# A change to a kernel

A Trainium2 kernel in raw Bass. Each change is traced through the code before it is run; then its result is given, and at the end why.

## The inputs

From the reference program:

~~~python
D_MODEL = 1024
BATCH = 1
SEQ = 512
DEPTH = 2
DEC_BATCH = 8
DEC_SEQ = 1
PAST_LEN = 4096
PAGE_SIZE = 128
N_AB = (DEPTH + 1) // 2
N_C = DEPTH // 2
EPS = 1e-6
D_A = D_MODEL // 2
CONV_W = 31
H_B = 4
D_BV = D_MODEL // 2
D_BK = D_BV // 2
DK_B = D_BK // H_B
DV_B = D_BV // H_B
GATE_RANK = 16
GATE_TAU = 16.0
GLA_CHUNK = 64
D_IN_AB = 2 * D_A + 2 * D_BK + 2 * D_BV + GATE_RANK
H_C = 16
D_NOPE = 64
D_ROPE = 32
D_V = 64
R_Q = 384
R_KV = 256
D_IN_C = R_Q + R_KV + D_ROPE
ROPE_BASE = 10000.0
MLA_SCALE = (D_NOPE + D_ROPE) ** -0.5
Q_BLOCK = 128
H_P = 8
N_KEYS = 128
N_EXPERTS = N_KEYS * N_KEYS
D_KEY = 256
D_HALF = D_KEY // 2
TOPK = 16
PEER_BLOCK = 128
kernel_name = 'hybrid_conv_gla_mla_peer_step'
~~~

The reference program's inputs, by name, type and shape:

~~~text
x_prompt: float32 [1, 512, 1024]
x_sample: float32 [8, 1, 1024]
cache_ckv: float32 [1, 320, 128, 256]
cache_kpe: float32 [1, 320, 128, 32]
state_conv: float32 [1, 8, 30, 512]
state_gla: float32 [1, 8, 4, 64, 128]
page_table: int32 [8, 32]
ab_norm: float32 [1, 1024]
ab_w_in: float32 [1, 1024, 2576]
conv_w: float32 [1, 31, 512]
conv_b: float32 [1, 512]
conv_ln_g: float32 [1, 512]
conv_ln_b: float32 [1, 512]
gla_w_gate: float32 [1, 16, 256]
gla_b_gate: float32 [1, 256]
gla_head_g: float32 [1, 128]
ab_w_out: float32 [1, 1024, 1024]
c_norm: float32 [1, 1024]
c_w_in: float32 [1, 1024, 672]
c_q_norm: float32 [1, 384]
c_kv_norm: float32 [1, 256]
c_w_q_b: float32 [1, 384, 1536]
c_w_uk: float32 [1, 256, 16, 64]
c_w_uv: float32 [1, 256, 16, 64]
c_w_out: float32 [1, 1024, 1024]
ffn_norm: float32 [2, 1024]
peer_w_q: float32 [2, 1024, 2048]
peer_keys: float32 [2, 8, 2, 128, 128]
peer_u: float32 [2, 16384, 1024]
peer_v: float32 [2, 16384, 1024]
final_norm: float32 [1024]
~~~

## The kernel

This version passes the check below. Parts that the changes do not touch are left out, as marked.

~~~python
from contextlib import ExitStack
import itertools
import numpy as np
import concourse.bass as bass
from concourse import mybir
F32 = mybir.dt.float32
I32 = mybir.dt.int32
U32 = mybir.dt.uint32
ALU = mybir.AluOpType
ACT = mybir.ActivationFunctionType
AX = mybir.AxisListType
D_MODEL, SEQ, DEC_BATCH, PAST_LEN, PAGE = 1024, 512, 8, 4096, 128
# ... lines 13 to 16 left out
H_C, D_NOPE, D_ROPE, D_V, R_Q, R_KV = 16, 64, 32, 64, 384, 256
# ... lines 18 to 48 left out
def even_layer(nc, w, out, ident, x_sb):
    with ExitStack() as ctx:
        def sb(name, shape, dt=F32):
            return ctx.enter_context(nc.sbuf_tensor("a_" + name, shape, dt))
# ... lines 53 to 160 left out
        def _(sp):
            sp.dma_start(x_sb[:, 0, :], w["x_prompt"][0, 0:128, :]).then_inc(x_in[0], 16)
            sp.dma_start(ident[:], w["ident"]).then_inc(ident_in, 16)
# ... lines 164 to 228 left out
        def _(act):
# ... lines 230 to 268 left out
            def rows_out(t):
                bank = ps[3 - t % 2]
                act.wait_ge(row_ps, t + 1)
                nc.scalar.copy(v[:, t, :], bank[:, 0:512]).then_inc(row_act, 1)
# ... lines 273 to 280 left out
            def bT_out(t):
                act.wait_ge(bT_ps, t + 1)
                nc.scalar.copy(xT[:, 4:8, cols_of(t)], ps[3][:, 512 * (t % 2):512 * (t % 2) + 512].rearrange("p (c n) -> p c n", c=4)).then_inc(bT_ready, 1)
            act.wait_ge(chan_ps, 1)
            nc.scalar.copy(halves(glow[:]), pair(ps[0])).then_inc(chan_act, 1)
            act.wait_ge(chan_ps, 2)
            nc.scalar.copy(halves(kT[:, 0, 0:TOK]), pair(ps[1])).then_inc(chan_act, 1)
# ... lines 288 to 294 left out
            nc.scalar.copy(halves(kT[:, 1, 0:TOK]), pair(ps[0])).then_inc(chan_act, 1)
# ... lines 296 to 320 left out
            nc.scalar.copy(qk_cols(0, 2), ps[0][:, :].rearrange("p (a n) -> p a n", a=2)).then_inc(kdt_ready, 1)
            nc.scalar.copy(k_rows[:], ps[1][:, 0:DK_B]).then_inc(krow_ready, 1)
# ... lines 323 to 326 left out
            nc.scalar.copy(v_smp[:], ps[3][:, 0:128]).then_inc(smp_v, 1)
# ... lines 328 to 336 left out
            nc.scalar.copy(u_rows[:], ps[2][0:PAD, 0:512]).then_inc(tail_ready, 1)
            nc.scalar.copy(us_rows[:], ps[2][0:DEC_BATCH, 512:1024]).then_inc(tail_ready, 1)
# ... lines 339 to 344 left out
            nc.scalar.copy(xT[:, 4:8, SEQ:PADDED], ps[3][:, 512:640].rearrange("p (c n) -> p c n", c=4)).then_inc(bT_ready, 1)
# ... lines 346 to 356 left out
            for j in range(4):
                nc.scalar.copy(y_smp[:, 256 * j:256 * j + 256], ps[0][32 * j:32 * j + DEC_BATCH, 0:256]).then_inc(ys_ready, 1)
        @block.vector
        def _(dve):
# ... lines 361 to 539 left out
            step(nc.vector.tensor_reduce(conv[:, :, SEQ:TOK], ubuf[:], AX.X, ALU.add))
# ... lines 541 to 563 left out
        def _(pe):
            pe.wait_ge(ident_in, 16)
            def turn_rows(t):
# ... lines 567 to 570 left out
                for k in range(KC):
                    last = nc.tensor.transpose(ps[2 + t % 2][:, 128 * k:128 * k + n], xs[0:n, t % 2, 128 * k:128 * k + 128], ident[0:n, 0:n])
# ... lines 573 to 653 left out
            def turn_keys():
                pe.wait_ge(kD_ready, 1)
                pe.wait_ge(lev_used, 15)
                for c in range(NT):
                    for g in range(2):
                        nc.tensor.transpose(ps[0][:, 256 * c + 128 * g:256 * c + 128 * g + 128], kD[:, g, 128 * c:128 * c + 128], ident[:])
                pe.wait_ge(lev_used, 16)
                for h in range(H_B):
                    rows = slice(64 * (h % 2), 64 * (h % 2) + 64)
                    last = nc.tensor.matmul(ps[1][32 * h:32 * h + 32, 0:DK_B], kT[rows, h // 2, SEQ:PADDED], ident[rows, rows], start=True, stop=True)
# ... lines 664 to 684 left out
            def b_transposed(t):
# ... lines 686 to 691 left out
                for c in range(4):
                    at = 512 * (t % 2) + 128 * c
                    last = nc.tensor.transpose(ps[3][:, at:at + 128], b_rows[:, t % 2, 128 * c:128 * c + 128], ident[:])
                last.then_inc(bT_ps, 1)
            def last_rows():
                pe.wait_ge(u_ready, 4)
                pe.wait_ge(row_act, 2 * NT)
                for c in range(4):
                    nc.tensor.transpose(ps[2][0:PAD, 128 * c:128 * c + 128], u[:, c, SEQ:SEQ + PAD], ident[:])
                    last = nc.tensor.transpose(ps[2][0:DEC_BATCH, 512 + 128 * c:512 + 128 * c + 128], u[:, c, PAD + SEQ:PAD + TOK], ident[:])
# ... lines 702 to 724 left out
            def sample_turned():
                pe.wait_ge(smp_b, 1)
                nc.tensor.transpose(ps[3][:, 512:640], b_smp[:], ident[:]).then_inc(bT_ps, 1)
# ... lines 728 to 840 left out
def peer_layer(nc, w, layer, ident, x_sb, out=None):
    with ExitStack() as ctx:
        def sb(name, shape, dt=F32):
            return ctx.enter_context(nc.sbuf_tensor(f"p{layer}_{name}", shape, dt))
        def psum(name, shape):
            return ctx.enter_context(nc.psum_tensor(f"p{layer}_{name}", shape, F32))
# ... lines 847 to 899 left out
        turn = psum("turn", [128, D_MODEL])
# ... lines 901 to 973 left out
        def _(act):
# ... lines 975 to 983 left out
            def xT_out(t):
                act.wait_ge(xT_ps, t + 1)
                nc.scalar.copy(xT[:], turn[:, :].rearrange("p (k n) -> p k n", k=KC)).then_inc(xT_ready, 1)
# ... lines 987 to 991 left out
            def smp_xT_out():
                act.wait_ge(smp_xT_ps, 1)
                act.wait_ge(zeroed, 2)
                src = turn[:, :].rearrange("p (k n) -> p k n", k=KC)[:, :, 0:DEC_BATCH]
                for u in range(2):
                    for twin in range(2):
                        at = DEC_BATCH * u + 16 * twin
                        nc.scalar.copy(xT_smp[:, u, :, at:at + DEC_BATCH], src).then_inc(smp_xT, 1)
            def smp_spread_out():
                act.wait_ge(smp_spread, 1)
                nc.scalar.copy(x_smp[:], turn[:, :]).then_inc(smp_full, 1)
            def q_out(i):
# ... lines 1004 to 1007 left out
                else:
                    nc.scalar.copy(q_rows[:], q_bank[:, 0:D_KEY]).then_inc(q_ready, 1)
            def qT_out(i, dst):
                act.wait_ge(qT_ps, i + 1)
                nc.scalar.copy(dst, q_bank[:, 256:512].rearrange("p (c n) -> p c n", c=2)).then_inc(qT_ready, 1)
            def s_out(m):
# ... lines 1014 to 1016 left out
                nc.scalar.copy(s[:].rearrange("p c n -> p (c n)"), s_bank[:, 0:256]).then_inc(s_ready, 1)
            def smp_s_out():
                act.wait_ge(smp_s_ps, 1)
                nc.scalar.copy(s_smp[:].rearrange("p c n -> p (c n)"), s_bank[:, 0:256]).then_inc(smp_s, 1)
# ... lines 1021 to 1025 left out
            def weigh(slot, gate, unit=ident, n=128):
# ... lines 1027 to 1117 left out
        def _(dve):
# ... lines 1119 to 1125 left out
            def first_tile():
# ... lines 1127 to 1130 left out
                nc.vector.tensor_tensor(xT[:], turn[:, :].rearrange("p (k n) -> p k n", k=KC), bc(gain_col[:].unsqueeze(2), [128, KC, 128]), ALU.mult).then_inc(xT_ready, 1)
# ... lines 1132 to 1173 left out
            def lookup_first(dst):
# ... lines 1175 to 1186 left out
                nc.vector.tensor_reduce(sel[:, :, at], hit[:, :, at, :], AX.X, ALU.add).then_inc(early, 1)
                dve.wait_ge(early, 5)
                nc.vector.scalar_tensor_tensor(out=dst[:, at], in0=sel[:, 0, at], scalar=float(N_KEYS), in1=sel[:, 1, at], op0=ALU.mult, op1=ALU.add).then_inc(routed_early, 1)
            def lookup_second(dst):
# ... lines 1191 to 1202 left out
                nc.vector.tensor_reduce(sel[:, :, at], hit[:, :, at, :], AX.X, ALU.add).then_inc(looked, 1)
                dve.wait_ge(looked, 4)
                nc.vector.scalar_tensor_tensor(out=dst[:, at], in0=sel[:, 0, at], scalar=float(N_KEYS), in1=sel[:, 1, at], op0=ALU.mult, op1=ALU.add).then_inc(routed, 1)
            def lookup(r, dst):
# ... lines 1207 to 1217 left out
                nc.vector.tensor_reduce(sel[:].rearrange("p c k -> p (c k)"), hit[:].rearrange("p c k j -> p (c k) j"), AX.X, ALU.add).then_inc(looked, 1)
# ... lines 1219 to 1329 left out
        def _(pe):
            def transpose_x(t):
# ... lines 1332 to 1337 left out
                for k in range(KC):
                    last = nc.tensor.transpose(turn[:, 128 * k:128 * k + 128], src[:, 128 * k:128 * k + 128], ident[:])
                last.then_inc(xT_ps, 1)
            def smp_transpose_x():
                pe.wait_ge(smp_x, 1)
                pe.wait_ge(xT_ready, SMP_NORM // H_P + 1)
                for k in range(KC):
                    last = nc.tensor.transpose(turn[:, 128 * k:128 * k + DEC_BATCH], x_smp[0:DEC_BATCH, 128 * k:128 * k + 128], ident[0:DEC_BATCH, 0:DEC_BATCH])
                last.then_inc(smp_xT_ps, 1)
            def smp_spread_x():
                pe.wait_ge(smp_xT, 4)
                for b in range(2):
                    last = nc.tensor.matmul(turn[:, 512 * b:512 * b + 512], spread[:], x_smp[0:DEC_BATCH, 512 * b:512 * b + 512], start=True, stop=True)
# ... lines 1351 to 1367 left out
            def transpose_q(i):
                pe.wait_ge(q_ready, i + 1)
                for c in range(2):
                    last = nc.tensor.transpose(q_bank[:, 256 + 128 * c:256 + 128 * c + 128], q_rows[:, 128 * c:128 * c + 128], ident[:])
# ... lines 1372 to 1443 left out
def latent_projections(nc, w, out, ident, x_sb, smp):
    with ExitStack() as ctx:
        def sb(name, shape, dt=F32):
            return ctx.enter_context(nc.sbuf_tensor("c_" + name, shape, dt))
# ... lines 1448 to 1566 left out
        def _(act):
# ... lines 1568 to 1584 left out
            def latent_out(t):
                act.wait_ge(latT_ps, t + 1)
                lat, rope = ps[1][:, 512:768].rearrange("p (c n) -> p c n", c=2), ps[1][:, 768:896]
                if t == NT:
                    nc.scalar.copy(smp["ckvT"][:], lat[:, :, 0:DEC_BATCH])
                    nc.scalar.copy(smp["kpeT"][:], rope[0:32, 0:DEC_BATCH]).then_inc(rope_copied, 2)
                    return
                nc.scalar.copy(ckvT[:, :, cols_of(t)], lat).then_inc(ckvT_ready, 1)
                by_parity = kT.rearrange("p (a o) n -> p o a n", o=2)
                nc.scalar.copy(by_parity[64:128, 0, :, cols_of(t)], bc(rope[64:128].unsqueeze(1), [64, H_C // 2, 128])).then_inc(rope_copied, 1)
                nc.scalar.copy(by_parity[0:64, 1, :, cols_of(t)], bc(rope[0:64].unsqueeze(1), [64, H_C // 2, 128])).then_inc(rope_copied, 1)
            def v_out(t):
                act.wait_ge(v_ps, t + 1)
                nc.scalar.copy(v[:, t, :], ps[1][:, :]).then_inc(v_ready, 1)
            def k_out(g):
                act.wait_ge(k_ps, g + 1)
                nc.scalar.copy(kT[64:128, 4 * g + 1:4 * g + 4:2, :], k_at(g)[64:128, :].rearrange("p (a n) -> p a n", a=2)).then_inc(k_odd, 1)
# ... lines 1602 to 1607 left out
            def weights_out(i):
# ... lines 1609 to 1612 left out
                nc.scalar.copy(p_blocks(h, t), pT_at[i % 2][:, 0:128 * (t + 1)].rearrange("p (b n) -> p b n", n=128)).then_inc(pT_ready, 1)
# ... lines 1614 to 1639 left out
            nc.scalar.copy(smp["qn2"][:], bc(qs[:, :, 0:64].unsqueeze(2), [128, 4, 2, 64])).then_inc(qn_out, 1)
# ... lines 1641 to 1766 left out
        def _(pe):
            def turn_rows(t):
# ... lines 1769 to 1772 left out
                for k in range(KC):
                    last = nc.tensor.transpose(ps[3][:, 128 * k:128 * k + n], xs[0:n, t % 2, 128 * k:128 * k + 128], ident[0:n, 0:n])
# ... lines 1775 to 1786 left out
            def turn_latents(t):
# ... lines 1788 to 1791 left out
                for c in range(3):
                    nc.tensor.transpose(ps[1][:, 128 * c:128 * c + n], cq[0:n, t % 2, 128 * c:128 * c + 128], ident[0:n, 0:n])
                for c in range(2):
                    nc.tensor.transpose(ps[1][:, 512 + 128 * c:512 + 128 * c + n], ckv[0:n, t % 2, 128 * c:128 * c + 128], ident[0:n, 0:n])
                nc.tensor.transpose(ps[1][:, 768:768 + n], kz[0:n, t % 2].rearrange("p r d -> p (r d)"), ident[0:n, 0:n]).then_inc(latT_ps, 1)
# ... lines 1797 to 1852 left out
            def turn_weights(i):
# ... lines 1854 to 1856 left out
                for b in range(i % NT + 1):
                    last = nc.tensor.transpose(pT_at[i % 2][:, 128 * b:128 * b + 128], sm[:, i % 4, 128 * b:128 * b + 128], ident[:])
# ... lines 1859 to 1898 left out
            sample_queries()
            queries(1)
            scores(0)
            scores(1)
            scores(2)
            for i in range(NU):
                h, t = divmod(i, NT)
                if i + 3 < NU:
                    scores(i + 3)
                turn_weights(i)
                if t == 0 and h + 2 < H_C:
                    queries(h + 2)
                if t == 1 and h and h % 2 == 0:
                    weighted(h // 2 - 1)
            weighted(H_C // 2 - 1)
            pe.wait_ge(wout_in, 16)
            for t in range(NT):
                if t >= 2:
                    pe.wait_ge(y_used, t - 1)
                elif t == 0:
                    pe.wait_ge(max_ready, NU)
                for b in range(2):
                    for k in range(KC):
                        if b == 0 and t == 0 and k == KC - 1:
                            pe.wait_ge(o_used, H_C // 2)
                        last = nc.tensor.matmul(ps[t % 2][:, 512 * b:512 * b + 512], oT[:, k, cols_of(t)], w_out[:, k, 512 * b:512 * b + 512], start=(k == 0), stop=(k == KC - 1))
                last.then_inc(y_ps, 1)
def latent_sample(nc, w, ident, x_sb, smp):
    B, NQ = DEC_BATCH, 4
    BUFS, KEYS_8, PIECES = PAST_BUFS, PAST_PIECE, PAST_PIECES
    G = NP // NQ
    M = 2 * H_C
    KEYS = NQ * 128
    TURNS = G // 2 + 2
    HALF = G // 2
    with ExitStack() as ctx:
        def sb(name, shape, dt=F32):
            return ctx.enter_context(nc.sbuf_tensor("d_" + name, shape, dt))
        sem = signals(nc, ctx, "d_")
        w_up = sb("w_up", [128, 2 * H_C * D_V])
        w_ukT = w_up[:, :].rearrange("p (h r) -> p h r", h=H_C // 2)
        w_uv = w_up[:, :].rearrange("p (c n) -> p c n", c=2)
        four = smp["four"]
        fold = sb("fold", [128, 128])
        fold_h = sb("fold_h", [128, H_C])
        one = sb("one", [1, 1])
        past, past_in = smp["past"][:].rearrange("p (b g r) -> p b g r", b=BUFS, g=PIECES), smp["past_in"]
        def latent(b, slot, c=None):
            at, n = (R_KV * (slot % KEYS_8), R_KV) if c is None else (R_KV * (slot % KEYS_8) + 128 * c, 128)
            return past[:, b % BUFS, slot // KEYS_8, at:at + n]
        W_OUT_IN = (B - 3) % BUFS
        w_out = past[:, W_OUT_IN].rearrange("p s r -> p (s r)")[:, 0:KC * D_MODEL].rearrange("p (k n) -> p k n", k=KC)
        qnT = sb("qnT", [128, H_C // 2, B])
        qlT = sb("qlT", [128, 2, B, M])
        qpT = sb("qpT", [128, B, NQ, M])
        qp_self = sb("qp_self", [32, B, M])
        self_s = sb("self_s", [128, B, B])
        ckvT = sb("ckvT", [128, HALF, 2, KEYS])
        turned_c = sb("turned_c", [128, TURNED_BUFS, KEYS_8, R_KV + D_ROPE])
        kpeT = sb("kpeT", [128, HALF, 128])
        sc = sb("sc", [128, 2 * KEYS])
        self_e = sb("self_e", [128, 128])
        pT = sb("pT", [128, G, 128])
        self_pT = sb("self_pT", [128, M])
        m1 = sb("m1", [128, 2])
        mx = sb("mx", [1, M])
        nmx = sb("nmx", [1, 4, M])
        nbias = sb("nbias", [128, 1])
        sums = sb("sums", [128, 3])
        total = sb("total", [128, 1])
        inv = sb("inv", [128, 1])
        o_n = sb("o_n", [128, R_KV])
        olT = sb("olT", [128, 2, H_C, B])
        oT = sb("oT", [128, KC, B])
        y_row = sc[0:B, :]
        turn = [ctx.enter_context(nc.psum_tensor(f"d_turn{i}", [128, 1024], F32)) for i in range(2)]
        s_bank = ctx.enter_context(nc.psum_tensor("d_s", [128, 2 * KEYS], F32))
        m_bank = ctx.enter_context(nc.psum_tensor("d_m", [128, 512], F32))
        o_bank = ctx.enter_context(nc.psum_tensor("d_o", [128, 2 * R_KV], F32))
        m1_row, bias_col, total_cols = m_bank[0:1, 0:128], m_bank[:, 128:129], m_bank[:, 132:135]
# ... lines 1979 to 1984 stand in the diff
            piece = 2 * b + j // 2
            by_slot = turned_c[:, piece % TURNED_BUFS, :, 0:R_KV].rearrange("p g (c s q) -> p c s g q", c=2, s=KEYS_8)
            return by_slot[:, c, NQ * (j % 2):NQ * (j % 2) + NQ]
        def turned_rope(b, j):
            at = R_KV + 16 * (j % 2)
            return turned_c[:, (2 * b + j // 2) % TURNED_BUFS, :, at:at + 16]
        uk_in, fold_in, uv_in, wout_in, consts = sem("uk_in"), sem("fold_in"), sem("uv_in"), sem("wout_in"), sem("consts")
        qnT_ps, qnT_ready, ql_ps, ql_ready, qp_ps, qp_ready, self_ps, self_ready = (sem(n) for n in (
            "qnT_ps", "qnT_ready", "ql_ps", "ql_ready", "qp_ps", "qp_ready", "self_ps", "self_ready"))
        turn_ps, turn_act, turn_dve, s_ps = sem("turn_ps"), sem("turn_act"), sem("turn_dve"), sem("s_ps")
        max_ready, m1_ready, m1T_ps, mx_ready, nmx_ready, bias_ps, bias_ready, e_ready, self_e_ready = (sem(n) for n in (
            "max_ready", "m1_ready", "m1T_ps", "mx_ready", "nmx_ready", "bias_ps", "bias_ready", "e_ready", "self_e_ready"))
        self_turn_ps, self_pT_ready, total_ps, total_ready, inv_ready, o_ps, o_used, fold_ps, olT_ready = (sem(n) for n in (
            "self_turn_ps", "self_pT_ready", "total_ps", "total_ready", "inv_ready", "o_ps", "o_used", "fold_ps", "olT_ready"))
        oT_ps, oT_ready, y_ps, y_rows, y_used = sem("oT_ps"), sem("oT_ready"), sem("y_ps"), sem("y_rows"), sem("y_used")
        turned_in = [[sem(f"turned_in_{by}{i}") for i in range(TURNED_BUFS)] for by in ("sync", "pool")]
        block = ctx.enter_context(nc.Block())
        KPE, PT, LAST = 0, 5, 0
        GROUP_TURN = (1, 2, 3, 4)
        def turn_count(i, b, half):
            return (2 * HALF + 3) * b - 2 * (b > 0) + (1 + half * (b == B) if i == KPE else 2 * i + half)
        def turned(i, b, half=1):
            if i % 2 == 0:
                return turn_dve, 5 * b + (1 if i == KPE else i + half)
            return turn_act, 6 * b - 2 * (b > 0) + i + half
        def bank(i, half):
            return turn[i % 2][:, KEYS * half:KEYS * half + KEYS]
        def weights_use(b):
            return (PT, b + 1) if b + 1 < B else (LAST, B)
        def weights_turned(b):
            return turned(PT, b + 1) if b + 1 < B else turned(1, B)
        @block.sync
        def _(sp):
            sp.dma_start(w_ukT, w["w_ukT"]).then_inc(uk_in, 16)
            sp.dma_start(fold[:], w["fold"]).then_inc(fold_in, 16)
            sp.dma_start(fold_h[:], w["fold_h"]).then_inc(fold_in, 16)
            def load_turned(piece):
                starts = [nc.sync.value_load(smp["turned_ids"][0:1, at:at + 1], min_val=0, max_val=w["cache_turned"].shape[0] - 128)
                          for at in range(KEYS_8 * piece, KEYS_8 * piece + KEYS_8)]
                if piece >= TURNED_BUFS:
                    sp.wait_ge(s_ps, 2 * ((piece - TURNED_BUFS) // 2 + 1))
                for k, row in enumerate(starts):
                    sp.dma_start(turned_c[:, piece % TURNED_BUFS, k, :], w["cache_turned"][bass.ds(row, 128), :]).then_inc(turned_in[0][piece % TURNED_BUFS], 16)
            load_turned(0)
            load_turned(2)
            sp.wait_ge(ql_ps, 1)
            sp.dma_start(w_uv, w["c_w_uv"][0].rearrange("(k p) h n -> p k (h n)", p=128)).then_inc(uv_in, 16)
            for piece in range(4, 2 * B, 2):
                load_turned(piece)
            sp.wait_ge(o_ps, B - 2)
            sp.dma_start(w_out, w["c_w_out"][0].rearrange("(k p) n -> p k n", p=128)).then_inc(wout_in, 16)
        @block.gpsimd
        def _(pool):
            nc.gpsimd.memset(one[:], 1.0).then_inc(consts, 1)
            nc.gpsimd.memset(self_s[:], NEG_MASK).then_inc(consts, 1)
            nc.gpsimd.memset(self_e[:], 0.0).then_inc(consts, 1)
            def gather_turned(piece):
                if piece >= TURNED_BUFS:
                    pool.wait_ge(s_ps, 2 * ((piece - TURNED_BUFS) // 2 + 1))
                for k in range(KEYS_8):
                    at = KEYS_8 * piece + k
                    nc.gpsimd.indirect_dma_start(out=turned_c[:, piece % TURNED_BUFS, k, :], out_offset=None, in_=w["cache_turned"],
                                                 in_offset=bass.IndirectOffsetOnAxis(ap=smp["turned_ids"][:, at:at + 1], axis=0)
                                                 ).then_inc(turned_in[1][piece % TURNED_BUFS], 16)
            gather_turned(1)
            gather_turned(3)
            for b in range(1, B):
                if 2 * b + 3 < 2 * B:
                    gather_turned(2 * b + 3)
                if b + 2 < B:
                    pool.wait_ge(o_ps, b)
                    gather_past(nc, w, smp, b + 2)
        @block.scalar
        def _(act):
            act.wait_ge(qnT_ps, 1)
            for odd in range(2):
                rows = slice(64 * odd, 64 * odd + 64)
                nc.scalar.copy(qnT[rows].rearrange("p (i j) b -> p i j b", j=2),
                               turn[1][rows, 512:1024].rearrange("p (i j o n) -> p o i j n", i=4, j=2, o=2)[:, odd, :, :, 0:B]).then_inc(qnT_ready, 1)
            def latent_queries_out():
                act.wait_ge(ql_ps, 1)
                for twin in range(2):
                    for odd in range(2):
                        nc.scalar.copy(qlT[:, :, :, H_C * twin:H_C * twin + H_C].rearrange("p c b (a o) -> p o c a b", o=2)[:, odd],
                                       s_bank[:, 512 * odd:512 * odd + 128].rearrange("p (c a b) -> p c a b", c=2, a=8)).then_inc(ql_ready, 1)
                act.wait_ge(consts, 3)
            def page_out(b, g):
                for half in range(2):
                    act.wait_ge(turn_ps, turn_count(GROUP_TURN[g], b, half))
# ... lines 2074 to 2080 stand in the diff
                    act.wait_ge(self_turn_ps, b)
                    act.wait_ge(turn_ps, turn_count(*weights_use(b - 1), 1))
                for half in range(2):
                    at = slice(KEYS * half, KEYS * half + KEYS)
                    nc.scalar.activation(sc[:, at], s_bank[:, at], ACT.Exp, bias=nbias[:], scale=MLA_SCALE, accum_out=sums[:, half:half + 1]).then_inc(e_ready, 1)
                nc.scalar.activation(self_e[:, 0:B], self_s[:, b, :], ACT.Exp, bias=nbias[:], scale=MLA_SCALE, accum_out=sums[:, 2:3]).then_inc(self_e_ready, 1)
            def weights_out(b):
                for half in range(2):
                    act.wait_ge(turn_ps, turn_count(*weights_use(b), half))
                    nc.scalar.copy(pT[:, NQ * half:NQ * half + NQ, :].rearrange("p g n -> p (g n)"), bank(1, half)).then_inc(turn_act, 1)
                act.wait_ge(self_turn_ps, b + 1)
                nc.scalar.copy(self_pT[:], self_turned[:, 0:M]).then_inc(self_pT_ready, 1)
            for b in range(B):
                page_out(b, 0)
                if b == 0:
                    latent_queries_out()
                if b:
                    exps(b - 1)
                page_out(b, 2)
                if b:
                    weights_out(b - 1)
            exps(B - 1)
            weights_out(B - 1)
            act.wait_ge(oT_ps, 1)
            nc.scalar.copy(oT[:].rearrange("p k b -> p (k b)"), m_bank[:, 0:64]).then_inc(oT_ready, 1)
            act.wait_ge(y_ps, 1)
            for j in range(4):
                nc.scalar.copy(y_row[:, 256 * j:256 * j + 256], turn[0][32 * j:32 * j + B, 0:256]).then_inc(y_rows, 1)
        @block.vector
        def _(dve):
            dve.wait_ge(qp_ps, 1)
            src = turn[1][:, 0:512].rearrange("p (h n) -> p n h", h=H_C)[:, 0:B]
            for twin in range(2):
                at = slice(H_C * twin, H_C * twin + H_C)
                nc.vector.tensor_copy(qp_self[:, :, at], src[0:32]).then_inc(qp_ready, 1)
                nc.vector.tensor_tensor(qpT[:, :, :, at], bc(src.unsqueeze(2), [128, B, NQ, H_C]), bc(four[:].unsqueeze(1).unsqueeze(3), [128, B, NQ, H_C]), ALU.mult).then_inc(qp_ready, 1)
            def self_out():
                dve.wait_ge(consts, 3)
                dve.wait_ge(self_ps, 1)
                nc.vector.tensor_copy(self_s[0:M].rearrange("p a b -> p (a b)")[:, 0:B * B:B + 1], m_bank[0:M, 0:B]).then_inc(self_ready, 1)
                dve.wait_ge(self_ready, 1)
            def rope_out(b):
                dve.wait_ge(turn_ps, turn_count(KPE, b, 0))
                nc.vector.tensor_copy(kpeT[:].rearrange("p g n -> p (g n)"), bank(0, 0)).then_inc(turn_dve, 1)
            def page_out(b, g):
                for half in range(2):
                    dve.wait_ge(turn_ps, turn_count(GROUP_TURN[g], b, half))
                    nc.vector.tensor_copy(buf(g)[:, half, :], bank(0, half)).then_inc(turn_dve, 1)
            def partial_max(b):
                dve.wait_ge(s_ps, 2 * (b + 1))
                nc.vector.tensor_reduce(m1[:, 0:1], s_bank[:, :], AX.X, ALU.max).then_inc(max_ready, 1)
                dve.wait_ge(max_ready, b + 1)
                if b:
                    dve.wait_ge(m1T_ps, b)
# ... lines 2135 to 2141 stand in the diff
                nc.vector.tensor_scalar(nmx[:], bc(mx[:].unsqueeze(1), [1, 4, M]), -MLA_SCALE, None, ALU.mult).then_inc(nmx_ready, 1)
            def normed(b):
                dve.wait_ge(total_ps, b + 1)
                nc.vector.tensor_reduce(total[:], total_cols, AX.X, ALU.add).then_inc(total_ready, 1)
                dve.wait_ge(total_ready, b + 1)
                nc.vector.reciprocal(inv[:], total[:]).then_inc(inv_ready, 1)
                dve.wait_ge(inv_ready, b + 1)
                dve.wait_ge(o_ps, b + 1)
                if b:
                    dve.wait_ge(fold_ps, b)
                nc.vector.tensor_scalar(o_n[:], o_bank[:, 0:R_KV], inv[:], None, ALU.mult).then_inc(o_used, 1)
            def folded(b):
                dve.wait_ge(fold_ps, b + 1)
                nc.vector.tensor_copy(olT[:, :, :, b], fold_out.rearrange("p (c h) -> p c h", c=2)).then_inc(olT_ready, 1)
            for b in range(B):
                rope_out(b)
                if b >= 2:
                    folded(b - 2)
                if b:
                    largest(b - 1)
                page_out(b, 1)
                page_out(b, 3)
# ... lines 2164 to 2173 stand in the diff
                dve.wait_ge(y_rows, 2 * n + 2)
                at = slice(512 * n, 512 * n + 512)
                nc.vector.tensor_tensor(x_sb[0:B, NT, at], x_sb[0:B, NT, at], y_row[:, at], ALU.add).then_inc(y_used, 1)
        @block.tensor
        def _(pe):
            for i in range(4):
                last = nc.tensor.transpose(turn[1][:, 512 + 128 * i:512 + 128 * i + 128], smp["qn2"][:, i].rearrange("p o n -> p (o n)"), ident[:])
            last.then_inc(qnT_ps, 1)
            for i in range(4):
                last = nc.tensor.transpose(turn[1][:, 128 * i:128 * i + 128], smp["qp4"][:, i].rearrange("p r d -> p (r d)"), ident[:])
            last.then_inc(qp_ps, 1)
            def latent_queries():
                pe.wait_ge(uk_in, 16)
                for h in range(H_C):
                    rows = slice(64 * (h % 2), 64 * (h % 2) + 64)
                    for c in range(2):
                        at = 512 * (h % 2) + 64 * c + 8 * (h // 2)
                        last = nc.tensor.matmul(s_bank[:, at:at + 8], w_ukT[rows, h // 2, 128 * c:128 * c + 128], qnT[rows, h // 2, :], start=True, stop=True)
                last.then_inc(ql_ps, 1)
            def self_scores():
                pe.wait_ge(ql_ready, 4)
                for b in range(B):
                    dst = m_bank[0:M, b:b + 1]
                    for c in range(2):
                        nc.tensor.matmul(dst, qlT[:, c, b, :], smp["ckvT"][:, c, b:b + 1], start=(c == 0), stop=False)
                    last = nc.tensor.matmul(dst, qp_self[:, b, :], smp["kpeT"][:, b:b + 1], start=False, stop=True)
                last.then_inc(self_ps, 1)
            def turn_free(i, b, half):
                if i == KPE or i == 2 and half == 1:
                    if b:
                        pe.wait_ge(*turned(4, b - 1, half))
                elif i >= 2:
                    pe.wait_ge(*turned(i - 2, b, half))
                elif b:
                    pe.wait_ge(*turned(PT if b > 1 else 3, b - 1, half))
            def turn_rope(b):
                turn_free(KPE, b, 0)
                for g in range(NQ):
                    if g % 2 == 0:
                        pe.wait_ge(past_in[b % BUFS][g // 2], 16 * (b // BUFS + 1))
                    at = KEYS_8 * R_KV + 128 * (g % 2)
                    last = nc.tensor.transpose(turn[0][:, 128 * g:128 * g + 128], past[:, b % BUFS, g // 2, at:at + 128], ident[:])
                last.then_inc(turn_ps, 1)
            def turn_pages(b, g):
                i = GROUP_TURN[g]
                for c in range(2):
                    turn_free(i, b, c)
                    for a in range(NQ):
                        last = nc.tensor.transpose(turn[i % 2][:, KEYS * c + 128 * a:KEYS * c + 128 * a + 128], latent(b, NQ * g + a, c), ident[:])
                    last.then_inc(turn_ps, 1)
            def scores(b, half):
                if half == 0:
                    for g in range(4):
                        pe.wait_ge(*turned(GROUP_TURN[g], b))
                else:
                    for piece in (2 * b, 2 * b + 1):
                        pe.wait_ge(turned_in[piece % 2][piece % TURNED_BUFS], 16 * KEYS_8 * (piece // (2 * TURNED_BUFS) + 1))
                pe.wait_ge(*turned(KPE, b))
                if b:
                    pe.wait_ge(e_ready, 2 * b - 1 + half)
                for c in range(2):
                    for j in range(4):
                        dst = s_bank[group(j), KEYS * half:KEYS * half + KEYS]
                        if half == 0:
                            nc.tensor.matmul(dst, qlT[:, c, b, :], buf(j)[:, c, :], start=(c == 0), stop=False)
                        else:
                            nc.tensor.matmul(dst.rearrange("h (s g q) -> h s g q", s=NQ, g=KEYS_8), qlT[:, c, b, :], turned_slots(b, j, c), start=(c == 0), stop=False)
                for a in range(NQ):
                    for j in range(4):
                        at = KEYS * half + 128 * a
                        dst = s_bank[group(j), at:at + 128]
                        if half == 0:
                            last = nc.tensor.matmul(dst, qpT[:, b, a, :], kpeT[:, j, :], start=False, stop=(a == NQ - 1))
                        else:
                            last = nc.tensor.matmul(dst.rearrange("h (g q) -> h g q", g=KEYS_8), qpT[:, b, a, :], turned_rope(b, j), start=False, stop=(a == NQ - 1))
# ... lines 2249 to 2262 stand in the diff
                    turn_free(*((PT, b + 1) if b + 1 < B else (1, B)), half)
                    for q in range(NQ * half, NQ * half + NQ):
                        last = nc.tensor.transpose(turn[1][:, 128 * q:128 * q + 128], sc[:, 128 * q:128 * q + 128], ident[:])
                    last.then_inc(turn_ps, 1)
# ... lines 2267 to 2272 stand in the diff
                if b == 0:
                    pe.wait_ge(fold_in, 32)
                nc.tensor.matmul(total_cols, fold[:], sums[:], start=True, stop=True).then_inc(total_ps, 1)
            def weighted(b):
                for piece in range(2, PIECES):
                    pe.wait_ge(past_in[b % BUFS][piece], 16 * (b // BUFS + 1))
                pe.wait_ge(*weights_turned(b))
                pe.wait_ge(self_pT_ready, b + 1)
                if b:
                    pe.wait_ge(o_used, b)
                for q in range(G):
# ... lines 2284 to 2289 stand in the diff
            def fold_heads(b):
                pe.wait_ge(o_used, b + 1)
                if b:
                    pe.wait_ge(olT_ready, b)
                for c in range(2):
                    last = nc.tensor.matmul(fold_out[:, H_C * c:H_C * c + H_C], o_n[:, 128 * c:128 * c + 128], fold_h[:], start=True, stop=True)
                last.then_inc(fold_ps, 1)
            for b in range(B):
                turn_rope(b)
                if b == 0:
                    pe.wait_ge(qnT_ready, 2)
                    pe.wait_ge(qp_ready, 4)
                if b >= 2:
                    fold_heads(b - 2)
                turn_pages(b, 0)
                if b == 0:
                    latent_queries()
                if b == 1:
                    pe.wait_ge(self_ready, 1)
                    pe.wait_ge(consts, 3)
                if b:
                    turn_max(b - 1)
                turn_pages(b, 1)
                if b:
                    spread_max(b - 1)
                turn_pages(b, 2)
                if b == 0:
                    self_scores()
                turn_pages(b, 3)
                scores(b, 0)
                if b:
                    turn_weights(b - 1)
                scores(b, 1)
# ... lines 2323 to 2331 stand in the diff
            fold_heads(B - 1)
            pe.wait_ge(olT_ready, B)
            pe.wait_ge(uv_in, 16)
            for h in range(H_C):
                rows = slice(64 * (h % 2), 64 * (h % 2) + 64)
                for c in range(2):
                    last = nc.tensor.matmul(m_bank[rows, 8 * (h // 2):8 * (h // 2) + 8], w_uv[:, c, 64 * h:64 * h + 64], olT[:, c, h, :], start=(c == 0), stop=(c == 1))
            last.then_inc(oT_ps, 1)
            pe.wait_ge(oT_ready, 1)
            pe.wait_ge(wout_in, 16)
            for k in range(KC):
                for j in range(4):
                    last = nc.tensor.matmul(turn[0][32 * j:32 * j + B, 0:256], oT[:, k, :], w_out[:, k, 256 * j:256 * j + 256], start=(k == 0), stop=(k == KC - 1))
            last.then_inc(y_ps, 1)
PAST_BUFS, PAST_PIECE, PAST_PIECES = 3, 8, NP // 8
TURNED_BUFS = 3
ROW = PAST_PIECE * (R_KV + D_ROPE)
def sample_buffers(nc, ctx):
    def sb(name, shape, dt=F32):
        return ctx.enter_context(nc.sbuf_tensor("smp_" + name, shape, dt))
    sem = signals(nc, ctx, "smp_")
    return {"past": sb("past", [128, PAST_BUFS * PAST_PIECES * ROW]), "past_in": [[sem(f"past_in{b}_{g}") for g in range(PAST_PIECES)] for b in range(PAST_BUFS)],
            "turned_ids": sb("turned_ids", [128, 128], I32), "row_ids": sb("row_ids", [128, DEC_BATCH * PAST_PIECES], I32), "four": sb("four", [128, 4]),
            "ckv": sb("ckv", [128, R_KV]), "ckvT": sb("ckvT", [128, 2, DEC_BATCH]), "kpeT": sb("kpeT", [32, DEC_BATCH]),
            "qn2": sb("qn2", [128, 4, 2, D_NOPE]), "qp4": sb("qp4", [128, 4, 4, D_ROPE])}
def constants():
    p = np.arange(128)
    masks = np.zeros((128, LEVELS + 1, 128), np.int32)
    for l in range(LEVELS):
        hf = 64 >> l
        masks[:, l, :] = ((p[:, None] // (2 * hf) == p[None, :] // (2 * hf))
                          & (p[:, None] // hf % 2 == 0) & (p[None, :] // hf % 2 == 1))
    masks[:, LEVELS, :] = np.eye(128)
    pos = np.full((128, NT + 1), PAST_LEN, np.float32)
    pos[:, 0:NT] = 128 * np.arange(NT)[None, :] + p[:, None]
    inv = np.power(np.float32(ROPE_BASE), -np.arange(D_ROPE // 2, dtype=np.float32) / np.float32(D_ROPE // 2)).astype(np.float32)
    ang = (pos[:, :, None] * inv).astype(np.float32)
    cos, sin = np.cos(ang).astype(np.float32), np.sin(ang).astype(np.float32)
    c = np.ascontiguousarray(np.concatenate([cos, cos], axis=2)[:, 0:NT].transpose(2, 1, 0)).reshape(D_ROPE, SEQ)
    s = np.ascontiguousarray(np.concatenate([-sin, sin], axis=2)[:, 0:NT].transpose(2, 1, 0)).reshape(D_ROPE, SEQ)
    one = np.ones((D_ROPE, SEQ), np.float32)
    return {"cos2": np.concatenate([cos, cos], axis=2), "sin2": np.concatenate([-sin, sin], axis=2),
            "causal": np.concatenate([np.zeros((128, SEQ - 128)), np.where(p[None, :] <= p[:, None], 0.0, NEG_MASK)], axis=1).astype(np.float32),
            "turn_q": np.stack([np.concatenate([one, one, c, s]), np.concatenate([c, s, one, one])], axis=1),
            "four": (p[:, None] // D_ROPE == np.arange(4)[None, :]).astype(np.float32),
            "ident": np.eye(128, dtype=np.float32),
            "fold": (p[:, None] % 32 == p[None, :] % 32).astype(np.float32),
            "fold_h": (p[:, None] % 32 == np.arange(H_C)[None, :]).astype(np.float32), "level_masks": masks,
            "own_row32": (p[:, None] % 32 == np.arange(DEC_BATCH)[None, :]).astype(np.float32),
            "own_col32": np.tile(np.eye(DEC_BATCH, 32, dtype=np.float32)[None], (128, 1, 1)),
            "iota16": np.tile(np.arange(TOPK, dtype=np.float32), (128, 1)),
            "spread": (p[None, :] // TOPK == np.arange(DEC_BATCH)[:, None]).astype(np.float32),
            "spread8": (p[None, :] % DEC_BATCH == np.arange(DEC_BATCH)[:, None]).astype(np.float32),
            "own_row": (p[:, None] % DEC_BATCH == np.arange(DEC_BATCH)[None, :]).astype(np.float32),
            "low_half": np.stack([p % 32 < 16, p % 32 >= 16], axis=1).astype(np.float32),
            "lane": p.astype(np.float32)[:, None],
            "sixteenth": (p % TOPK).astype(np.float32)[:, None]}
def laid_out(a):
    def cols(v):
        return np.ascontiguousarray(v.reshape(-1, 128).T)
    def query_columns():
        q = a["c_w_q_b"][0].reshape(R_Q, H_C // 2, 2, D_NOPE + D_ROPE)
        nope, pe = q[..., :D_NOPE], q[..., D_NOPE:]
        turned = np.concatenate([pe[..., 16:], pe[..., :16]], axis=-1)
        even, odd = np.concatenate([nope, pe, turned], axis=-1)[:, :, 0], np.concatenate([pe, turned, nope], axis=-1)[:, :, 1]
        return np.ascontiguousarray(np.stack([even, odd], axis=2)).reshape(R_Q, H_C * 128)
    def turned_cache():
        ckv = a["cache_ckv"][0].reshape(-1, 16, 8, 2, 128).transpose(0, 4, 3, 2, 1).reshape(-1, 128, R_KV)
        kpe = a["cache_kpe"][0].reshape(-1, 16, 2, 4, D_ROPE).transpose(0, 3, 4, 2, 1).reshape(-1, 128, D_ROPE)
        return np.ascontiguousarray(np.concatenate([ckv, kpe], axis=2)).reshape(-1, R_KV + D_ROPE)
    def low_rows(g):
        rows = np.zeros((4, 32, D_BK), g.dtype)
        rows[:, 32 - GATE_RANK:] = g
        return rows.reshape(128, D_BK)
    return {
        "gate_rows": lambda: low_rows(a["gla_w_gate"][0]),
        "w_qx": query_columns,
        "ab_norm_cols": lambda: cols(a["ab_norm"][0]),
        "conv_w_cols": lambda: np.ascontiguousarray(a["conv_w"][0].reshape(CONV_W, 4, 128).transpose(2, 1, 0)),
        "chan_cols": lambda: np.ascontiguousarray(np.stack([cols(a[n][0]) for n in ("conv_b", "conv_ln_g", "conv_ln_b")], axis=1)),
# ... lines 2412 to 2426 left out
def program(nc, w, out):
    with ExitStack() as ctx:
        ident = ctx.enter_context(nc.sbuf_tensor("ident", [128, 128], F32))
        x_sb = ctx.enter_context(nc.sbuf_tensor("x_sb", [128, NT + 1, D_MODEL], F32))
        even_layer(nc, w, out, ident, x_sb)
        peer_layer(nc, w, 0, ident, x_sb)
        with ExitStack() as odd:
            smp = sample_buffers(nc, odd)
            latent_projections(nc, w, out, ident, x_sb, smp)
            latent_sample(nc, w, ident, x_sb, smp)
        peer_layer(nc, w, 1, ident, x_sb, out)
# ... lines 2438 to 2448 left out
    arrays.update((k, a) for k, a in constants().items() if k in _USED)
    arrays.update((k, f()) for k, f in laid_out({n: np.asarray(a) for n, a in inputs.items()}).items() if k in _USED)
# ... lines 2451 to 2456 left out
~~~

## The check

Each version is built for the chip and then run in the instruction-level simulator with its race detector on. The run must end, and the outputs must be finite and agree with the reference within bounds. A version can fail by a data race, a semaphore race, a deadlock, NaN or inf, wrong values, a read of memory that it has not written, or a refusal by the build. The simulator fills memory that was never written with NaN and refuses most reads of bytes that still belong to an earlier tile.

## Change 1, to the kernel above

~~~diff
--- before.py
+++ after.py
@@ -1979,6 +1979,10 @@
         fold_out, self_turned = m_bank[:, 192:192 + 2 * H_C], m_bank[:, 256:384]
         def group(j):
             return slice(M * j, M * j + M)
+        def max_row(b):
+            return m1_row if b < B - 1 else turn[0][0:1, 0:128]
+        def max_bias(b):
+            return bias_col if b < B - 1 else turn[0][:, 128:129]
         def buf(g):
             return ckvT[:, g]
         def turned_slots(b, j, c):
@@ -2074,7 +2078,7 @@
                     nc.scalar.copy(buf(g)[:, half, :], bank(1, half)).then_inc(turn_act, 1)
             def exps(b):
                 act.wait_ge(bias_ps, b + 1)
-                nc.scalar.copy(nbias[:], bias_col).then_inc(bias_ready, 1)
+                nc.scalar.copy(nbias[:], max_bias(b)).then_inc(bias_ready, 1)
                 act.wait_ge(bias_ready, b + 1)
                 if b:
                     act.wait_ge(total_ps, b)
@@ -2135,7 +2139,7 @@
                 nc.vector.tensor_tensor(m1[:, 1:2], m1[:, 0:1], self_s[:, b, b:b + 1], ALU.max).then_inc(m1_ready, 1)
             def largest(b):
                 dve.wait_ge(m1T_ps, b + 1)
-                nc.vector.tensor_reduce(mx[:], m1_row.rearrange("p (j h) -> p h j", j=4), AX.X, ALU.max).then_inc(mx_ready, 1)
+                nc.vector.tensor_reduce(mx[:], max_row(b).rearrange("p (j h) -> p h j", j=4), AX.X, ALU.max).then_inc(mx_ready, 1)
                 dve.wait_ge(mx_ready, b + 1)
                 if b:
                     dve.wait_ge(bias_ps, b)
@@ -2164,10 +2168,11 @@
                 if b == 0:
                     self_out()
                 partial_max(b)
+                if b == B - 1:
+                    largest(b)
                 if b:
                     normed(b - 1)
             folded(B - 2)
-            largest(B - 1)
             normed(B - 1)
             folded(B - 1)
             for n in range(2):
@@ -2249,14 +2254,14 @@
                 last.then_inc(s_ps, 1)
             def turn_max(b):
                 pe.wait_ge(m1_ready, b + 1)
-                if b:
+                if 0 < b < B - 1:
                     pe.wait_ge(olT_ready, b)
-                nc.tensor.transpose(m1_row, m1[:, 1:2], ident[:]).then_inc(m1T_ps, 1)
+                nc.tensor.transpose(max_row(b), m1[:, 1:2], ident[:]).then_inc(m1T_ps, 1)
             def spread_max(b):
                 pe.wait_ge(nmx_ready, b + 1)
                 if b:
                     pe.wait_ge(bias_ready, b)
-                nc.tensor.matmul(bias_col, nmx[:].rearrange("p j h -> p (j h)"), one[:], start=True, stop=True).then_inc(bias_ps, 1)
+                nc.tensor.matmul(max_bias(b), nmx[:].rearrange("p j h -> p (j h)"), one[:], start=True, stop=True).then_inc(bias_ps, 1)
             def turn_weights(b):
                 for half in range(2):
                     pe.wait_ge(e_ready, 2 * b + 1 + half)
@@ -2267,6 +2272,8 @@
                 pe.wait_ge(self_e_ready, b + 1)
                 if b:
                     pe.wait_ge(self_pT_ready, b)
+                if b == B - 1:
+                    pe.wait_ge(olT_ready, b)
                 nc.tensor.transpose(self_turned, self_e[:], ident[:]).then_inc(self_turn_ps, 1)
             def total_sums(b):
                 pe.wait_ge(self_pT_ready, b + 1)
@@ -2284,6 +2291,8 @@
                     for j in range(4):
                         slot = NQ * (4 * (q // 4) + j) + q % 4
                         nc.tensor.matmul(o_bank[group(j), 0:R_KV], pT[:, q, group(j)], latent(b, slot), start=(q == 0), stop=(q == G - 1 and j > 0))
+                    if b == B - 2 and q == HALF - 1:
+                        turn_max(B - 1)
                 nc.tensor.matmul(o_bank[group(0), 0:R_KV], self_pT[:], smp_rows(b), start=False, stop=True).then_inc(o_ps, 1)
             def smp_rows(b):
                 return smp["ckv"][:]
@@ -2323,9 +2332,8 @@
                 if b:
                     total_sums(b - 1)
                     weighted(b - 1)
+            spread_max(B - 1)
             fold_heads(B - 2)
-            turn_max(B - 1)
-            spread_max(B - 1)
             turn_weights(B - 1)
             total_sums(B - 1)
             weighted(B - 1)
~~~

### Trace

**Step 1. The hunks in order.** B = 8, so B - 1 = 7, G = 8 and HALF = 4.
- Hunk 1: `max_row(b)` and `max_bias(b)` give the m_bank places for b < 7. For b = 7 they give `turn[0][0:1, 0:128]` and `turn[0][:, 128:129]`, both in the first 2 KiB bank of turn[0].
- Hunk 2: the ACT copy into nbias reads `max_bias(b)`.
- Hunk 3: the DVE reduction into mx reads `max_row(b)`.
- Hunk 4: DVE runs `largest(7)` after `partial_max(7)`, ahead of `normed(6)`; the old call after `folded(6)` goes.
- Hunk 5: `turn_max` drops its olT_ready wait at b = 7 and writes `max_row(b)`; `spread_max` writes `max_bias(b)`.
- Hunk 6: `turn_weights(7)` gains `pe.wait_ge(olT_ready, b)` with b = 7 before writing self_turned in m_bank.
- Hunk 7: `weighted(6)` calls `turn_max(7)` after q = 3.
- Hunk 8: the tail becomes spread_max(7), fold_heads(6), turn_weights(7), total_sums(7), weighted(7).

**Step 2. Names and operands.** `turn` is built before the new functions are called, and every function is a closure of the same scope. The row is one partition by 128 fp32, the transpose of `m1[:, 1:2]`. The column is 128 by 1, as bias_col was. Both are PSUM destinations of TensorE, read by VectorE and ScalarE in fp32, each with one PSUM input. The Trainium skill's PSUM page allows these accesses. For b = 0 to 6 the functions return the old places.

**Step 3. Is turn[0] free when turn_max(7) writes it?** Its users at b = 7 are i = 0 (rope), 2 and 4, all copied out by DVE. Before this point PE has run scores(7, 0), which executes `pe.wait_ge(*turned(GROUP_TURN[g], b))` for i = 2 and 4, then `pe.wait_ge(*turned(KPE, b))`. For i = 4, half = 1 the value is 5·7 + 5 = 40 on turn_dve, which is the last of DVE's five copies in each of eight trips. So all reads of both halves have completed. turn_weights(6) writes turn[1] only, and weights_out(6) reads `bank(1, half)`. No earlier access to turn[0] is open.

**Step 4. Does the wait inside weighted(6) close a cycle?** PE waits m1_ready ≥ 8. That comes from partial_max(7), which waits s_ps ≥ 16 and m1T_ps ≥ 7. scores(7, 0) and scores(7, 1) precede weighted(6) on PE, as does turn_max(6), so both values arrive. DVE reaches partial_max(7) after rope_out(7), folded(5), largest(6) and two page_out calls. Their inputs are turn_ps, fold_ps ≥ 6, m1T_ps ≥ 7 and bias_ps ≥ 6, all from PE work issued earlier.

weighted(6) also needs o_used ≥ 6, from normed(5) in DVE's trip 6, ahead of anything here. It needs self_pT_ready ≥ 7 from weights_out(6) on ACT, whose exps(6) uses bias_ps ≥ 7 from spread_max(6), issued earlier in PE's trip 7. No cycle through these.

**Step 5. The reordered DVE tail.** largest(7) waits m1T_ps ≥ 8, given in the middle of weighted(6); then mx_ready ≥ 8 from its own reduction; then bias_ps ≥ 7, from spread_max(6). It raises nmx_ready to 8. Only then comes normed(6): total_ps ≥ 7 from total_sums(6), o_ps ≥ 7 from the end of weighted(6), fold_ps ≥ 6 from fold_heads(5). PE needs nothing from normed(6) until fold_heads(6), which waits o_used ≥ 7.

PE meanwhile runs spread_max(7): nmx_ready ≥ 8 and bias_ready ≥ 7, the latter from exps(6). fold_heads(6) raises fold_ps to 7; folded(6) raises olT_ready to 7. turn_weights(7) waits e_ready ≥ 15, which exps(7) supplies after bias_ps ≥ 8 and total_ps ≥ 7, then waits olT_ready ≥ 7. The chain runs to the end: normed(7) and folded(7) raise o_used and olT_ready to 8.

**Step 6. The mx, nmx and m1 buffers.** Can the reduction in largest(7) overwrite mx while the earlier scaling reads it? turn_max(7) follows spread_max(6) on PE, which waited nmx_ready ≥ 7, the completion of that scaling. nmx is rewritten after bias_ps ≥ 7. m1 is rewritten in partial_max(7) after m1T_ps ≥ 7, and never again.

**Step 7. Removed wait, m_bank.** The old olT_ready ≥ 7 in turn_max kept PE off m_bank while folded(6) read fold_out. What does PE write in m_bank between fold_heads(6) and that wait's new place? turn_weights(7) first writes turn[1], then waits olT_ready, then writes self_turned. spread_max(7) writes turn[0]. Nothing falls in the gap.

The other m_bank readers remain. normed(6) reads total_cols, and fold_heads(6) waits o_used ≥ 7 after that read. ACT's self_pT copy for b = 6 is done before total_sums(6), by self_pT_ready ≥ 7. ACT's copy for b = 7 waits self_turn_ps ≥ 8, hence olT_ready ≥ 7, so folded(6) cannot be reading beside it.

**Step 8. Collisions in turn[0].** The skill's PSUM page says any two engines in one bank and quadrant at once collide, reads included. Sequence: PE transpose, m1T_ps 8, DVE reduction, mx_ready 8, nmx_ready 8, PE matmul, bias_ps 8, ACT copy, bias_ready 8. Each link is a completion increment with a wait.

DVE makes no later read of turn[0]. ACT's copy into nbias can run beside fold_heads(6) and folded(6), but those use m_bank, which is a different bank. The next PE write to turn[0] is the y product, behind e_ready ≥ 16, which follows bias_ready ≥ 8 on ACT. y_ps then orders ACT's final reads.

**Step 9. The open accumulation groups.** turn_max(7) lands between q = 3 and q = 4 of o_bank's sums. A matmul with `first_mm` clears only its own bank, by the PSUM page, and this output lies in turn[0]. The o_bank bits stay. The y product begins each 32-partition quadrant with `start=(k == 0)`, so leftovers of row and column in turn[0] do not enter it; ACT reads only the 8 rows written in each.

**Step 10. nbias and self_e on ACT.** exps(7) writes nbias after weights_out(6), which itself waited self_turn_ps ≥ 7. PE issued that transpose behind `pe.wait_ge(self_e_ready, b + 1)`, so the last exp of b = 6 that reads nbias is complete. sums is guarded by total_ps ≥ 7, sc by the turn_ps count for turn_weights(6), self_e by self_turn_ps ≥ 7.

**Step 11. Weighing.** No fault found on any path. The riskiest new access is the transpose into turn[0] during weighted(6); it is closed by `pe.wait_ge(*turned(GROUP_TURN[g], b))` in scores(7, 0). The dropped m_bank guard is closed by the new olT_ready wait in turn_weights. The forecast is that the version will pass.

Verdict before the run: it passes the check (chance of passing: 93 in 100).

### Result

The version passed the check.

## Why change 1 passed

A near version failed with a data race:

~~~text
PsumBankConflict: PSUM bank conflict (core 0): PE WRITE(d_m) and the earlier DVE READ(d_m) both use PSUM bank 6, partitions 0-31, and nothing orders them: the earlier instruction is DVE instruction #2665 and engine PE is only synchronized with DVE instructions through #2664.
Prior Instruction I-16604 : DVE TensorCopy wait:S[d_fold_ps]>=7 out=[dt.float32@d_olT_set+6:[[256, 128], [8, 32]]] in=[dt.float32@d_m_set+192:[[512, 128], [1, 32]]]  update:S[d_olT_ready]++1
[cut]
~~~

From that version to this one:

~~~diff
--- before.py
+++ after.py
@@ -2273,4 +2273,6 @@
                 if b:
                     pe.wait_ge(self_pT_ready, b)
+                if b == B - 1:
+                    pe.wait_ge(olT_ready, b)
                 nc.tensor.transpose(self_turned, self_e[:], ident[:]).then_inc(self_turn_ps, 1)
             def total_sums(b):
@@ -2278,6 +2280,4 @@
                 if b == 0:
                     pe.wait_ge(fold_in, 32)
-                if b == B - 1:
-                    pe.wait_ge(olT_ready, b)
                 nc.tensor.matmul(total_cols, fold[:], sums[:], start=True, stop=True).then_inc(total_ps, 1)
             def weighted(b):
~~~

The change drops the olT_ready wait from `turn_max` at b = 7, so the weakest place is m_bank. That wait had kept PE off the bank while `folded(6)` read `fold_out`. `turn_max(7)` and `spread_max(7)` now write turn[0], so PE's first m_bank write after `fold_heads(6)` is `nc.tensor.transpose(self_turned, self_e[:], ident[:])` in `turn_weights(7)`. The line that keeps this right is `pe.wait_ge(olT_ready, b)` under `if b == B - 1:`, directly before that transpose. Only `folded(6)` raises olT_ready to 7.

The near version held the same wait one function later, in `total_sums`, after the transpose had been issued. Its message names the DVE TensorCopy that waits `d_fold_ps` >= 7 and reads d_m from column 192. That is `folded(6)`. PE was synchronized only through #2664, and the copy is #2665. PE's `pe.wait_ge(o_used, b + 1)` in `fold_heads(6)` covers `normed(6)` but not the copy after it. The PE instruction is not printed; it is likely the self_turned transpose.

The columns differ, 192 to 223 against 256 to 383. The message counts a conflict by bank 6 and partitions 0-31, and the PSUM page of the Trainium skill states the same rule for two engines on one bank and quadrant.

The trace in hindsight. Step 7 decided it: it asked what PE writes to m_bank between `fold_heads(6)` and the new wait, and found nothing.

Step 6 has the clause "m1 is rewritten in partial_max(7) after m1T_ps ≥ 7". Both columns are written after m1T_ps >= 7, which DVE passed in `largest(6)`; column 1 is the column the transpose reads. Column 0 is written first, by the reduction behind s_ps >= 16. PE passed m1_ready >= 7 in `turn_max(6)` before issuing those scores.

G = 8 and HALF = 4 rest on NP, whose definition is left out; the two copies of `NQ` blocks into pT agree with 8. The pass settles the cycle questions of steps 4 and 5 for the simulator only. No chip run is shown.

To carry over. When a reorder moves a PE write in PSUM to another bank and drops its wait, find PE's next write into the old bank and check that PE is still ordered after the other engine's access there before that write, by that wait or by another that covers it; disjoint columns of one bank and quadrant do not help.
